# A change to a kernel

A Trainium2 kernel in raw Bass. Each change is traced through the code before it is run; then its result is given, and at the end why.

## The inputs

From the reference program:

~~~python
D_MODEL = 1024
BATCH = 1
SEQ = 256
DEPTH = 2
N_MIXERS = 4
D_FF = 2816
MEM_LEN = 256
X_HEADS = 4
X_HEAD_DIM = 128
X_WIDTH = X_HEADS * X_HEAD_DIM
POOL_WINDOWS = (2, 4, 8, 16)
POOL_GROUPS = len(POOL_WINDOWS)
POOL_GROUP_DIM = D_MODEL // POOL_GROUPS
DIFF_HEAD_DIM = 64
DIFF_HEADS = D_MODEL // (2 * DIFF_HEAD_DIM)
DIFF_QK = DIFF_HEADS * 2 * DIFF_HEAD_DIM
DIFF_V = DIFF_HEADS * 2 * DIFF_HEAD_DIM
Q_BLOCK = 128
MLSTM_HEADS = 4
MLSTM_HEAD_DIM = D_MODEL // MLSTM_HEADS
MLSTM_CONV = 4
MLSTM_CHUNK = 64
GLA_HEADS = 4
GLA_KEY_DIM = D_MODEL // 2 // GLA_HEADS
GLA_VALUE_DIM = D_MODEL // GLA_HEADS
GLA_GATE_RANK = 16
GLA_TAU = 16.0
GLA_CHUNK = 64
NORM_EPS = 1e-6
SUBLN_EPS = 1e-5
POOL_IN = D_MODEL + X_WIDTH
DIFF_IN = 2 * DIFF_QK + DIFF_V + X_WIDTH
MLSTM_IN = 4 * D_MODEL + 2 * MLSTM_HEADS + X_WIDTH
GLA_IN = 2 * GLA_HEADS * GLA_KEY_DIM + 2 * D_MODEL + GLA_GATE_RANK + X_WIDTH
MIX_OUT = D_MODEL + X_WIDTH
DEPTH_2 = 1
HEAD_DIM = 64
MOBA_HEADS = 8
def setup_inputs(seed=0):
    out = dict(first_inputs(seed))
    for name, value in second_inputs(seed + 1).items():
        if name != "x":
            out[name + "_2"] = value
    return out
def setup_inputs(seed=0):
    import zlib
    import numpy as np
    out = dict(_drawn_inputs(seed))
    spreads = {}
    factors = {'mem_norm_g': 6.435,
     'b_ada_2': 3.271,
     'norm_attn_2': 6.142,
     'norm_ffn_2': 6.134,
     'norm_final_2': 2.776}
    for name, (base, spread) in spreads.items():
        noise = np.random.default_rng([zlib.crc32(name.encode()), seed]).standard_normal(out[name].shape)
        drawn = base * np.exp(spread * noise) if base else spread * noise
        out[name] = __import__('jax').numpy.asarray(drawn.astype(out[name].dtype))
    for name, factor in factors.items():
        out[name] = (out[name] * factor).astype(out[name].dtype)
    return out
~~~

## The kernel

This version passes the check below. Parts that the changes do not touch are left out, as marked.

~~~python
import math
import concourse.bass as bass
from concourse import mybir
from contextlib import ExitStack
F32 = mybir.dt.float32
F32R = mybir.dt.float32r
I32 = mybir.dt.int32
U32 = mybir.dt.uint32
ALU = mybir.AluOpType
ACT = mybir.ActivationFunctionType
AX = mybir.AxisListType
D = 1024
T = 256
KT = D // 128
FF = 2816
FT = FF // 128
# ... lines 17 to 28 left out
def program(nc, a, out):
# ... lines 30 to 35 left out
    xt = sb("xt", [128, 2, D])
    ident = sb("ident", [128, 128])
    ones = sb("ones", [128, 128])
    cols = sb("cols", [128, 104])
    modc = sb("modc", [128, 48])
    badac = sb("badac", [128, 48])
    silc = sb("silc", [128, KT])
    eps = sb("eps", [128, 4])
    gmod = sb("gmod", [128, 2 * KT])
# ... lines 45 to 48 left out
    tk = sb("tk", [128, 16])
    M = sb("M", [128, 3072 + 8704])
    WR = sb("WR", [128, 2, 4096], F32, stage_a)
    WH = sb("WH", [128, 2, 2048], F32R, stage_a)
    WL = sb("WL", [128, 2, 2048], F32R, stage_a)
    hTh = sb("hTh", [128, KT, T], F32R, stage_a)
    hTl = sb("hTl", [128, KT, T], F32R, stage_a)
    actH = sb("actH", [128, FT, T], F32R, stage_a)
    actL = sb("actL", [128, FT, T], F32R, stage_a)
# ... lines 58 to 66 left out
    htok1 = sb("htok1", [128, D])
# ... lines 68 to 76 left out
    PX = ctx.enter_context(nc.psum_tensor("PX", [128, 2, 1024], F32))
    PA = [ctx.enter_context(nc.psum_tensor(f"P{i}", [128, 512], F32)) for i in range(4)]
    PXF = PX.rearrange("p a b -> p (a b)")
    P = PA + [PX[:, i // 2, (i % 2) * 512:(i % 2) * 512 + 512] for i in range(4)]
# ... lines 81 to 84 left out
    def view(at, *shape):
        n = math.prod(shape)
        v = M[:, at:at + n]
        if len(shape) == 1:
            return v
        names = "abcd"[:len(shape)]
        return v.rearrange(f"p ({' '.join(names)}) -> p {' '.join(names)}",
                           **dict(zip(names[1:], shape[1:])))
    NT = view(0, KT, T)
# ... lines 94 to 97 left out
    MX = 3072
# ... lines 99 to 128 left out
    sqj, xgj = view(0, 2, D), view(MX + 2048, 2, D)
    g1row = adaS[:].rearrange("p a b -> p (a b)")
    gtmp, gsqj = view(0, 4, 512), view(2048, 4, 512)
# ... lines 132 to 136 left out
    sks = [view(0, 16, 128), view(MX + 2048, 16, 128)]
# ... lines 138 to 140 left out
    pQ = view(MX, 4, 2, T)
# ... lines 142 to 144 left out
    skT = view(MX + 4096, 16, 128)
# ... lines 146 to 150 left out
    CALL_AT = {n: c + 2 for c, n in enumerate(CHOSEN)}
# ... lines 152 to 154 left out
    skin = view(MX + 6144, 16, 128)
    skw = view(MX + 6144, 2, 128)
    candw = view(MX + 6144, 256)
    hot = view(MX + 6144, 16, 16)
    gfin = view(MX + 6144, D)
    eidx = view(MX + 8192, 256).bitcast(I32)
    gate = view(MX + 8448, 2, 8, 16)
    gatec = view(MX + 8448, 256)
# ... lines 163 to 169 stand in the diff
        on_ready on_hi on_lo ik_sq ik_ss ik_std ik_ready idx_products idx_relu idx_summed masked_ready iota_ready pen_ready bias_landed
        sk_landed sk_tr sk_ready htok_tr htok_ready htok_moved sk_scores s_ready gdiff_ready gexp_ready gate_ready
        index_ready dots_ready gelu_ready coef_ready diag_ready v_used g2_diag g2_tr g2_ready gfin_landed
        update_done shifted_ready sqs_ready rstd_made xf_ready fss_ready fstd_ready y_ready stored peer_free""".split()
    S = {n: sem(n) for n in names}
# ... lines 175 to 180 left out
    def raw(slot, kind, h, part):
        r = WR[:, slot, :]
        if kind == "cols":
            return r.rearrange("p (k n) -> p k n", k=KT)[:, 4 * part:4 * part + 4, h * 256:h * 256 + 256]
# ... lines 185 to 199 left out
    phases = {}
# ... lines 201 to 205 left out
        phases[name] = dict(U=state["U"], C=c0, n=n, nc=len(chunks) - c0)
        state["U"] += n
    def cols_phase(name, w, starts, index=False):
        def add():
# ... lines 210 to 272 left out
    X_AFTER = {n: 4 * (i + 1) for i, n in enumerate(
        ["down00", "pool_out", "down01", "down10", "diff_out", "down11", "final", "out2"])}
    ATT = dict(mem0=0, mem1=4, diff=8, moba=16, dsa=24)
    NORMS = dict(up00=(0, G_NORM, 0), mem=(1, G_MEM, 1), pool_in=(2, G_NORM + 8, 2), up01=(3, G_NORM + 16, 3),
                 up10=(4, G_NORM + 24, 4), diff_in=(5, G_NORM + 32, 5), up11=(6, G_NORM + 40, 6), final=(7, G_FIN, None),
                 in2=(8, None, 7), wq=(9, None, 8))
    def operands(name):
        if name == "pool_in":
            return actH[:, 12:12 + KT], actL[:, 12:12 + KT]
        return hTh, hTl
# ... lines 283 to 285 left out
    TURNS = dict(up00=0, pool_in=1, up01=2, up10=3, diff_in=4, up11=5, in2=6, wq=7)
    X_FOR = dict(pool_in="down00", up01="pool_out", up10="down01", diff_in="down10", up11="diff_out")
    def turn_bank(name, pair):
        if name.startswith("up"):
# ... lines 290 to 295 stand in the diff
    diff_posted = {o: phases["diff_in"]["E"] + j + 1 for j, o in enumerate(DIFF_ORDER)}
    def heads_of(kind):
        if kind in ("mem0", "mem1"):
            l = int(kind[3])
            xq = xq1 if l else xq0
            return [dict(a=ATT[kind] + h, qk=[(xq[:, h], memK[:, l, h])], v=lambda s, h=h: memV[:, l, s, h * 128:h * 128 + 128],
                         scale=128.0 ** -0.5, base=4, rows=(0, 128), tile=8 + h, diff=False) for h in range(4)]
# ... lines 303 to 305 left out
    PAIRS = 8
    PAIR_SUM = [slice(0, 128), slice(128, W2)]
# ... lines 308 to 310 left out
    for i, (name, h) in enumerate([("down00", 2), ("down00", 5), ("pool_out", 0), ("pool_out", 2), ("down01", 0), ("down01", 3),
                                   ("down10", 0), ("down10", 3), ("diff_in", 10), ("down11", 0), ("down11", 1), ("down11", 2)]):
        ADA[(name, h)] = i
    ADA_BANK = dict(diff_in=P[2])
# ... lines 315 to 351 left out
    def _(sp):
        sp.dma_start(xt[:], a["x"][0].rearrange("(a p) n -> p a n", p=128)).then_inc(S["x_landed"], 16)
# ... lines 354 to 362 left out
        def load(c):
            kind, n, parts, special = chunks[c]
            if c >= 2:
                sp.wait_ge(S["lo_ready"], last_half[c - 2] + 1)
# ... lines 367 to 417 left out
        chain = Chain(pool, S["pool_chain"])
# ... lines 419 to 492 left out
            nc.gpsimd.tensor_scalar(bias1[:, h % 2], dist[:], -(2.0 ** -(h + 1)), None, ALU.mult).then_inc(S["bias_ready"], 1)
# ... lines 494 to 498 left out
            nc.gpsimd.tensor_scalar(bias1[:, h % 2], dist[:], -(2.0 ** -(h + 1)), None, ALU.mult).then_inc(S["bias_ready"], 1)
# ... lines 500 to 542 left out
    def _(pe):
        mm = nc.tensor.matmul
        def product(o, wh, wl, xh, xl, first, last, skip=False):
# ... lines 546 to 548 left out
        def cols_half(U, u, E, e, wait_bank=True, pieces=None, between=None, name=None):
            xh, xl = operands(name)
            pe.wait_ge(S["lo_part"], U + 1)
            if wait_bank:
                pe.wait_ge(S["bank_free"], E - 1)
            order = [(b, k) for b in range(2) for k in range(KT)]
            if pieces is not None:
                order = [(b, k) for k in range(KT) for b in range(2)]
            for i, (b, k) in enumerate(order):
                if i == (KT if pieces is None else 4) and between:
                    between()
                if i == (4 if pieces is None else 8):
                    pe.wait_ge(S["lo_ready"], U + 1)
                if pieces is not None and i % 4 == 0:
                    pe.wait_ge(S["hl_ready"], 4 * pieces + k // 2 + 1)
                c = k * 256 + b * 128
                last = product(P[bank0(name) + e][:, b * 256:b * 256 + 256], WH[:, u, c:c + 128], WL[:, u, c:c + 128],
                               xh[:, k], xl[:, k], k == 0 and (b == 0 or pieces is None), k == KT - 1, pieces is not None)
            last.then_inc(S["half_used"], 1)
        def values_half(U, E, name=None):
# ... lines 569 to 572 left out
            for t in range(2):
                o = P[4 + e][:, t * 256:t * 256 + 256]
                for k in range(KT):
# ... lines 576 to 578 left out
                    xh, xl = ah[:, k, t * 128:t * 128 + 128], al[:, k, t * 128:t * 128 + 128]
# ... lines 580 to 583 left out
        def rows_half(U, kt0, first, last_half, then=None, middle=None, bank3=None):
            pe.wait_ge(S["lo_part"], U + 1)
            def one(kk, q, t):
                k, w = kt0 + kk, slice(kk * 1024 + q * 512, kk * 1024 + q * 512 + 512)
                o, xh, xl = P[2 * t + q][:], actH[:, k, t * 128:t * 128 + 128], actL[:, k, t * 128:t * 128 + 128]
# ... lines 589 to 630 left out
        def turn_scaled(name, src):
            for pair in range(4):
                for kk in range(2):
                    k = 2 * pair + kk
                    for t in range(2):
                        o, x = turned(name, k)[:, t * 128:t * 128 + 128], src[:, t, k * 128:k * 128 + 128]
                        last = mm(o, x, tdiag[:, t], start=True, stop=True)
                last.then_inc(S["x_tr"], 1)
# ... lines 639 to 643 left out
        def ada(name, h):
# ... lines 645 to 652 left out
            bank = ADA_BANK.get(name, P[7])
# ... lines 654 to 660 left out
        def first_halves(name, n, before=None):
# ... lines 662 to 665 left out
        def up_product(u, e, h, kk, t):
            k, o = 4 * h + kk, P[4 + (e + t) % 4][:]
            w = slice(kk * 512, kk * 512 + 512)
            xh, xl = hTh[:, k, t * 128:t * 128 + 128], hTl[:, k, t * 128:t * 128 + 128]
# ... lines 670 to 687 left out
                            last.then_inc(S["tile_done"], 1)
# ... lines 689 to 709 left out
            last.then_inc(S["tile_done"], 1)
# ... lines 711 to 930 left out
        U, E = p["U"] + 1, p["E"] + 1
        u, o = U % 2, P[bank0("in2") + E % 2]
        pe.wait_ge(S["lo_ready"], U + 1)
        pe.wait_ge(S["bank_free"], E - 1)
# ... lines 935 to 937 left out
        for t in range(2):
            for k in range(KT):
                w = slice(k * 256 + 128, k * 256 + 132)
                xh, xl = hTh[:, k, t * 128:t * 128 + 128], hTl[:, k, t * 128:t * 128 + 128]
# ... lines 942 to 945 left out
        last.then_inc(S["half_used"], 1)
        half("in2", 2)
        pe.wait_ge(S["ik_sq"], 1)
        mm(P[6][:, 0:T], ones[:], relu2[:, 0], start=True, stop=True).then_inc(S["ik_ss"], 1)
        half("in2", 3)
        pe.wait_ge(S["g1_diag"], 1)
        for k in range(KT):
            last = mm(P[2 + k // 4][:, (k % 4) * 128:(k % 4) * 128 + 128], ones[:], adaW[:, k], start=True, stop=True)
        last.then_inc(S["g1_tr"], 1)
# ... lines 955 to 964 left out
        def pair_scores(i):
            a = ATT["moba"] + i
            pe.wait_ge(S["logits_ready"], a)
            pe.wait_ge(S["bank_free"], p["E"] + 4 + 3 * (i // 2))
# ... lines 969 to 986 left out
        def pair_weighted(i):
            a = ATT["moba"] + i
            pe.wait_ge(S["pt_ready"], a + 1)
            pe.wait_ge(S["bank_free"], p["E"] + 5 + 3 * (i // 2))
            for c in range(2):
                r, h = slice(64 * c, 64 * c + 64), 2 * i + c
                mm(P[7][r, T:2 * T], hV[:, 0, h * 64:h * 64 + 64], PTP[:, a % 2, c * T:c * T + T], start=True, stop=False,
                   skip_group_check=True)
                last = mm(P[7][r, T + 128:2 * T], hV[:, 1, h * 64:h * 64 + 64], PTP[:, a % 2, 2 * T + c * 128:2 * T + c * 128 + 128],
                          start=False, stop=True, skip_group_check=True)
            last.then_inc(S["o_done"], 1)
        def out2_half(v):
            pe.wait_ge(S["o_ready"], ATT["moba"] + 2 * v + 2)
            rows_half(phases["out2"]["U"] + v, 2 * v, v == 0, False)
        def out2_last():
            U = phases["out2"]["U"] + 3
            pe.wait_ge(S["lo_ready"], U + 1)
# ... lines 1004 to 1018 stand in the diff
            ahead, behind = around(i)
            if i == 0:
                half("in2", ahead[0])
            if i + 1 < PAIRS:
# ... lines 1023 to 1027 left out
            if i in OUT2_SLOTS:
                if OUT2_SLOTS[i] == 0:
                    pe.wait_ge(S["bank_free"], p["E"] + 14)
                    pe.wait_ge(S["g1_ready"], 2)
                out2_half(OUT2_SLOTS[i])
            for j in behind:
                half("in2", j)
# ... lines 1035 to 1068 stand in the diff
            pe.wait_ge(S["diag_ready"], r * 4 + (n + 1))
            for i in range(NG):
                for q in range(2):
                    last = mm(P[2 * t + q][:], diag[:, n % 2, i], rows_uv(n)[:, i, D + q * 512:D + q * 512 + 512],
                              start=n % GROUPS == 0 and i == 0, stop=n % GROUPS == GROUPS - 1 and i == NG - 1, skip_group_check=True)
# ... lines 1074 to 1084 stand in the diff
                experts(n)
        subkey_scores(7)
        pe.wait_ge(S["bank_free"], p["E"] + p["n"])
        experts(9)
        pe.wait_ge(S["g2_diag"], 1)
        for k in range(KT):
            last = mm(P[4 + k // 4][:, (k % 4) * 128:(k % 4) * 128 + 128], ones[:], g2d[:, k], start=True, stop=True)
# ... lines 1092 to 1100 left out
    def _(act):
        copy = ACT.Copy
        def split(U):
            if U >= len(half_of):
                return
            c, h = half_of[U]
            kind = chunks[c][0]
            if U >= 2:
                act.wait_ge(S["half_used"], U - 1)
            act.wait_ge(raw_landed[c % 2], slot_loads[c])
            for part in range(2):
                nc.scalar.activation(split_view(WH, U % 2, kind, part), raw(c % 2, kind, h, part), copy)\
                    .then_inc(S["hi_ready" if part else "hi_part"], 1)
        def split_loop(U, r):
            c, h = half_of[U]
            act.wait_ge(S["half_used"], r * 4 + (U - 1))
            act.wait_ge(raw_landed[c % 2], r * 32 + slot_loads[c])
            for part in range(2):
                nc.scalar.activation(split_view(WH, U % 2, "pair", part), raw(c % 2, "pair", h, part), copy)\
                    .then_inc(S["hi_ready" if part else "hi_part"], 1)
        def late_norm(name):
            n, gain, m = NORMS[name]
            i, xh = TURNS[name], operands(name)[0]
            def high(q):
                act.wait_ge(S["x_tr"], 4 * i + q + 1)
                for k in (2 * q, 2 * q + 1):
                    last = nc.scalar.activation(xh[:, k], turned(name, k), copy, scale=cols[:, gain + k:gain + k + 1])
                last.then_inc(S["hh_ready"], 1)
            def square(t):
                last = nc.scalar.activation(sqj[:, t], xt[:, t], ACT.Square, accum_out=ssum[:, t:t + 1])
                if t:
                    last.then_inc(S["sum_ready"], 1)
# ... lines 1133 to 1137 left out
            if name in X_FOR:
                act.wait_ge(S["x_ready"], X_AFTER[X_FOR[name]])
# ... lines 1140 to 1149 left out
            act.wait_ge(S["sum_ready"], i + 1)
            nc.scalar.activation(rtok, ssum, ACT.Sqrt, bias=eps[:, 0:1], scale=1.0 / D).then_inc(S["std_ready"], 1)
        def scale_row(n):
            act.wait_ge(S["row_made"], n + 1)
            nc.scalar.activation(rstd[:], P[2][:, 0:T], copy).then_inc(S["row_ready"], 1)
        def late_std(name):
            act.wait_ge(S["ss_ready"], 1)
            nc.scalar.activation(rstd[:], P[6][:, 0:T], ACT.Sqrt, bias=eps[:, 0:1], scale=1.0 / D)\
                .then_inc(S["std_ready"], 1)
# ... lines 1159 to 1164 left out
            nc.scalar.activation(tiles, bank[:], copy).then_inc(S["act_hi"], 1)
# ... lines 1166 to 1174 left out
                act.wait_ge(S["tile_done"], c0 + c + 1)
# ... lines 1176 to 1189 left out
                    act.wait_ge(S["tile_done"], r * 2 + (c0 + c + 1))
# ... lines 1191 to 1203 left out
        def attention(units, dense, late=lambda i: None):
            def exps(x):
# ... lines 1206 to 1214 left out
                for j in range(2):
                    last = nc.scalar.activation(LB[:, a % 2, j], LB[:, a % 2, j], ACT.Exp, bias=nmax(a, j), scale=1.0,
                                                accum_out=rsum(a, j))
# ... lines 1218 to 1235 left out
            def result(x):
                a = x["a"]
                act.wait_ge(S["o_done"], a + 1)
                if x["diff"]:
# ... lines 1240 to 1245 left out
                    for t in range(2):
                        last = nc.scalar.activation(junk[:, t], otok[:, h, t], ACT.Square, scale=r0s[:, 2 * h + t:2 * h + t + 1],
                                                    accum_out=ssd[:, 2 * h + t:2 * h + t + 1])
# ... lines 1249 to 1361 left out
        for n, (q, t) in enumerate(QUARTERS):
            c = slice(q * 512, q * 512 + 512)
            act.wait_ge(S["x_ready"], X_AFTER["down11"] - 3 + n)
            nc.scalar.activation(sqj[:, t, c], xt[:, t, c], ACT.Square, accum_out=fsums[:, 0, q, t:t + 1])
            act.wait_ge(S["xg_ready"], n + 1)
            last = nc.scalar.activation(xgj[:, t, c], xg[:, t, c], ACT.Square, accum_out=fsums[:, 1, q, t:t + 1])
        last.then_inc(S["fin_sums"], 1)
        act.wait_ge(S["fin_m"], 1)
        nc.scalar.activation(tk[:, 10:12], tk[:, 8:10], ACT.Sqrt).then_inc(S["std_ready"], 1)
        nc.scalar.activation(tk[:, 12:14], tk[:, 0:2], ACT.Sqrt, bias=eps[:, 0:1], scale=1.0 / D).then_inc(S["std_ready"], 1)
        split(phases["in2"]["U"] + 1)
        def shifted_high(name, gains, shift):
            for q in range(4):
                act.wait_ge(S["x_tr"], 4 * TURNS[name] + q + 1)
                for k in (2 * q, 2 * q + 1):
                    last = nc.scalar.activation(hTh[:, k], turned(name, k), ACT.Identity, bias=modc[:, shift + k:shift + k + 1],
                                                scale=gmod[:, gains + k:gains + k + 1])
                last.then_inc(S["hh_ready"], 1)
# ... lines 1380 to 1383 left out
        act.wait_ge(S["bank_free"], p["E"] + 2)
        nc.scalar.activation(relu2[:, 0], ikraw[:, 0:T], ACT.Square).then_inc(S["ik_sq"], 1)
        split(p["U"] + 4)
        act.wait_ge(S["ik_ss"], 1)
        nc.scalar.activation(rstd[:], P[6][:, 0:T], ACT.Sqrt, bias=eps[:, 0:1], scale=1.0 / 128).then_inc(S["ik_std"], 1)
        for k in range(KT):
            last = nc.scalar.activation(adaW[:, k], ident[:], copy, scale=modc[:, 16 + k:17 + k])
        last.then_inc(S["g1_diag"], 1)
# ... lines 1392 to 1399 left out
        act.wait_ge(S["g1_tr"], 1)
        for q in range(2):
            nc.scalar.activation(g1row[:, q * 512:q * 512 + 512], P[2 + q][:], copy).then_inc(S["g1_ready"], 1)
# ... lines 1403 to 1418 left out
        def pair_pt(i):
# ... lines 1420 to 1422 left out
            nc.scalar.activation(PTP[:, a % 2], PXF[:, 1024:1024 + 2 * W2], copy).then_inc(S["pt_ready"], 1)
        def pair_result(i):
            act.wait_ge(S["o_done"], ATT["moba"] + i + 1)
            nc.scalar.activation(actH[:, i], P[7][:, T:2 * T], copy).then_inc(S["o_hi"], 1)
        pair_exps(0)
        for i in range(PAIRS + 1):
            if i < PAIRS:
                pair_normalise(i)
            if i >= 4:
                pair_result(i - 1)
            if i + 1 < PAIRS:
                pair_exps(i + 1)
# ... lines 1435 to 1440 stand in the diff
                pair_result(i - 1)
            for j in behind:
# ... lines 1443 to 1469 stand in the diff
        def gate_exps(n):
            act.wait_ge(S["gdiff_ready"], n + 1)
            t, h = ALL_CALLS[n]
            nc.scalar.activation(gate[:, t, h], gate[:, t, h], ACT.Exp).then_inc(S["gexp_ready"], 1)
        def experts(n, r=0):
# ... lines 1475 to 1482 left out
            for i in range(NG):
                last = nc.scalar.activation(diag[:, g, i], ident[:], copy, scale=coef8[:, g, i:i + 1])
# ... lines 1485 to 1507 left out
        for q in range(2):
            nc.scalar.activation(P[4 + q][:], htok1[:, q * 512:q * 512 + 512], copy).then_inc(S["htok_moved"], 1)
        def variance(t):
            nc.scalar.activation(small[:, 50:51], eps[:, 0:1], ACT.Sqrt)
            for q in range(2):
                act.wait_ge(S["xf_ready"], 2 * t + q + 1)
                nc.scalar.activation(tmpf[:, q * 512:q * 512 + 512], xt[:, t, q * 512:q * 512 + 512], ACT.Square,
                                     accum_out=small[:, 44 + q:45 + q]).then_inc(S["fss_ready"], 1)
# ... lines 1516 to 1532 left out
    def _(dve):
        chain = Chain(dve, S["dve_chain"])
        tt, ts, stt = nc.vector.tensor_tensor, nc.vector.tensor_scalar, nc.vector.scalar_tensor_tensor
        def split(U):
            if U >= len(half_of):
                return
            c, h = half_of[U]
            kind = chunks[c][0]
            for part in range(2):
                dve.wait_ge(S["hi_ready" if part else "hi_part"], U + 1)
                tt(split_view(WL, U % 2, kind, part), raw(c % 2, kind, h, part), split_view(WH, U % 2, kind, part).bitcast(F32), ALU.subtract)\
                    .then_inc(S["lo_ready" if part else "lo_part"], 1)
        def split_part(U, part):
            c, h = half_of[U]
            kind = chunks[c][0]
            dve.wait_ge(S["hi_ready" if part else "hi_part"], U + 1)
            tt(split_view(WL, U % 2, kind, part), raw(c % 2, kind, h, part), split_view(WH, U % 2, kind, part).bitcast(F32), ALU.subtract)\
                .then_inc(S["lo_ready" if part else "lo_part"], 1)
# ... lines 1551 to 1556 left out
        def shifted_low(name, gains, shift):
            m = NORMS[name][2]
            for q in range(4):
                dve.wait_ge(S["hh_ready"], 4 * m + q + 1)
                for k in (2 * q, 2 * q + 1):
                    last = ts(NT[:, k], turned(name, k), gmod[:, gains + k:gains + k + 1], modc[:, shift + k:shift + k + 1],
                              ALU.mult, ALU.add)
                last.then_inc(S["shifted_ready"], 1)
                dve.wait_ge(S["shifted_ready"], 4 * (name == "wq") + q + 1)
                tt(hTl[:, 2 * q:2 * q + 2], NT[:, 2 * q:2 * q + 2], hTh[:, 2 * q:2 * q + 2].bitcast(F32), ALU.subtract)\
                    .then_inc(S["hl_ready"], 1)
        def token_scales(r):
            tt(tdiag, ident[:].unsqueeze(1).broadcast_to([128, 2, 128]), r.unsqueeze(2).broadcast_to([128, 2, 128]), ALU.mult)\
                .then_inc(S["rdiag"], 1)
        def col(at):
            return lambda k: cols[:, at + k:at + k + 1]
        def late_lo(name, q):
            _, gain, m = NORMS[name]
            xh, xl = operands(name)
# ... lines 1576 to 1585 left out
        def post_scaled(U, E, dst, bank=4):
# ... lines 1587 to 1589 left out
        def post_values(U, E, dst, bank=4):
# ... lines 1591 to 1594 left out
        def post_copy(U, E, dst, bank=4):
            dve.wait_ge(S["half_used"], U + 1)
            nc.vector.tensor_copy(dst, P[bank + E % 2][:].rearrange("p (a b) -> p a b", a=2)).then_inc(S["bank_free"], 1)
# ... lines 1598 to 1607 left out
        updates = []
        def add_update(U, gain, after=None):
            n = 3 * len(updates)
            updates.append(U)
            def update(q, t):
# ... lines 1613 to 1617 left out
                if gain is None:
                    tmp = gtmp[:, 2 * q + t]
# ... lines 1620 to 1660 left out
        def ffn(i, f, after=None, between=None):
            p = phases[f"up{i}{f}"]
            U, E, c0 = p["U"], p["E"], CHUNKS * (2 * i + f)
            def product(n, e, t, c):
                dve.wait_ge(S["sil_ready"], n + t + 1)
                if t == 0:
                    dve.wait_ge(S["act_tr"], c)
                stt(PRD[:, t], P[4 + (e + t) % 4][:, T:2 * T], rtok[:, t:t + 1], SIL[:, t], ALU.mult, ALU.mult).then_inc(S["bank_free"], 1)
            def lo_act(c, bank, lo, hi):
                dve.wait_ge(S["act_hi"], c + 1)
                tt(lo, bank[:], hi.bitcast(F32), ALU.subtract).then_inc(S["act_lo"], 1)
# ... lines 1672 to 1682 left out
            for t in range(2):
                dve.wait_ge(S["sil_ready"], 2 * c0 + t + 1)
                if c0 and t == 0:
                    dve.wait_ge(S["act_tr"], c0)
                stt(PRD[:, t], P[4 + (E + t) % 4][:, T:2 * T], rtok[:, t:t + 1], SIL[:, t], ALU.mult, ALU.mult).then_inc(S["bank_free"], 1)
# ... lines 1688 to 1705 left out
            add_update(p["U"] + p["n"], 0.5, after)
        def mix_lo(g):
            dve.wait_ge(S["mix_hi"], g + 1)
            tt(actL[:, 2 * g:2 * g + 2], ptmp[:, 2 * g:2 * g + 2], actH[:, 2 * g:2 * g + 2].bitcast(F32), ALU.subtract)\
                .then_inc(S["mix_lo"], 1)
# ... lines 1711 to 1717 stand in the diff
            for h in hs:
                nc.vector.max_index(i16[:, h, 0:8], v16[:, h, 0:8], sk[:, h])
            for h in hs:
                last = nc.vector.match_replace(skw[:, h % 2], v16[:, h, 0:8], sk[:, h], TAKEN)
# ... lines 1722 to 1728 left out
        def choose(t, h):
            wide = [128, 16, 16]
            nc.vector.tensor_copy(i16f[:, 2 * h:2 * h + 2], i16[:, 2 * h:2 * h + 2])
            chain(tt(cand[:, h], v16[:, 2 * h].unsqueeze(2).broadcast_to(wide), v16[:, 2 * h + 1].unsqueeze(1).broadcast_to(wide), ALU.add))
# ... lines 1733 to 1737 left out
            tt(gate[:, t, h], gs[:, h], gs[:, h, 0:1].broadcast_to([128, 16]), ALU.subtract).then_inc(S["gdiff_ready"], 1)
# ... lines 1739 to 1749 left out
            stt(eidx[:, at:at + 16], ps[:, 0], float(128), ps[:, 1], ALU.mult, ALU.add).then_inc(S["index_ready"], 1)
# ... lines 1751 to 1757 left out
        def attention(units, dense, late=lambda i: None):
            def logits(x):
# ... lines 1760 to 1763 left out
                if x["diff"]:
                    dve.wait_ge(S["bias_ready"], x["head"] + 1)
                    stt(panels(a), PX[:, 0].rearrange("p (c n) -> p c n", c=2)[:, :, 0:W2], 0.125,
                        bias1[:, x["head"] % 2].unsqueeze(1).broadcast_to([128, 2, W2]), ALU.mult, ALU.add).then_inc(S["logits_ready"], 1)
# ... lines 1768 to 1778 left out
            def rsums(x):
# ... lines 1780 to 1787 left out
                else:
                    nc.vector.reciprocal(st[:, rb(a) + 8:rb(a) + 10], st[:, rb(a) + 4:rb(a) + 6]).then_inc(S["rsum_ready"], 1)
# ... lines 1790 to 1816 left out
        nc.vector.tensor_copy(badac[:], P[2][:, 128:176]).then_inc(S["bank_free"], 4)
# ... lines 1818 to 1984 left out
        for t in range(2):
            ts(xt[:, t], xg[:, t], tk[:, 12 + t:13 + t], None, ALU.mult).then_inc(S["x_ready"], 2)
# ... lines 1987 to 1993 left out
        dve.wait_ge(S["half_used"], p["U"] + 2)
        nc.vector.tensor_copy(ikraw[:, 0:T + 8], P[bank0("in2") + (p["E"] + 1) % 2][:, 0:T + 8]).then_inc(S["bank_free"], 1)
# ... lines 1996 to 2000 left out
        tt(iK, ikraw[:, 0:T], rstd[:], ALU.mult).then_inc(S["ik_ready"], 1)
# ... lines 2002 to 2015 left out
        def topk(i):
# ... lines 2017 to 2025 left out
            if i == TOPK // 8 - 1:
                for t in range(2):
                    ts(pen[:, PAIR_SUM[t]], work[:, t, seen[t]], TAKEN / 2, NEG, ALU.is_gt, ALU.mult).then_inc(S["pen_ready"], 1)
        def pair_logits(i):
# ... lines 2030 to 2034 left out
            else:
                dve.wait_ge(S["bias_ready"], 8 + i - 3)
# ... lines 2037 to 2042 left out
        def pair_sums(i):
            a = ATT["moba"] + i
            dve.wait_ge(S["exp_done"], a + 1)
            nc.vector.reciprocal(st[:, rb(a) + 8:rb(a) + 12], st[:, rb(a) + 4:rb(a) + 8]).then_inc(S["rsum_ready"], 1)
        def pair_result(i):
            dve.wait_ge(S["o_hi"], 8 + i + 1)
            tt(actL[:, i], P[7][:, T:2 * T], actH[:, i].bitcast(F32), ALU.subtract).then_inc(S["o_ready"], 1)
        pair_logits(0)
        for i in range(PAIRS + 1):
            if i < PAIRS:
                pair_sums(i)
            if i + 1 < PAIRS:
                pair_logits(i + 1)
            for n in range(3 * i, 3 * i + 3):
                if n < TOPK // 8:
                    topk(n)
# ... lines 2059 to 2064 stand in the diff
                split(phases["out2"]["U"] + OUT2_SLOTS[i] + 2)
            for j in behind:
# ... lines 2067 to 2079 stand in the diff
            if n >= 2:
                dve.wait_ge(S["gelu_ready"], r * 4 + (n - 1))
            for i in range(NG):
                dve.wait_ge(uv_landed[ring(n)][i], r * 16 + 16 * turn(n))
                last = nc.vector.tensor_tensor_reduce(out=u[:, i, 0:D], in0=u[:, i, 0:D], in1=HTOK[n // GROUPS], scale=1.0, scalar=0.0,
                                                      op0=ALU.mult, op1=ALU.add, accum_out=dots[:, g, i:i + 1])
# ... lines 2086 to 2090 left out
            tt(coef8[:, g], gel8[:, g], gt, ALU.mult).then_inc(S["coef_ready"], 1)
# ... lines 2092 to 2094 left out
            if n in SORTED:
                subkeys(*SORTED[n])
            if n in CALL_AT:
                choose(*ALL_CALLS[CALL_AT[n]])
# ... lines 2099 to 2110 stand in the diff
            if j == 3:
                gates(1)
            for n in U_AFTER.get(j, ()):
                experts(n)
# ... lines 2115 to 2119 left out
        def add_experts(t):
# ... lines 2121 to 2123 left out
            for q in range(2):
                c = slice(q * 512, q * 512 + 512)
                chain(tt(tmpf[:, c], P[2 * t + q][:], g2bc[:, c], ALU.mult))
                tt(xt[:, t, c], xt[:, t, c], tmpf[:, c], ALU.add).then_inc(S["xf_ready"], 1)
        def finish(t):
            dve.wait_ge(S["fstd_ready"], t + 1)
            chain(nc.vector.reciprocal(small[:, 48 + t:49 + t], small[:, 46 + t:47 + t]))
            for q in range(2):
                c = slice(q * 512, q * 512 + 512)
                stt(xt[:, t, c], xt[:, t, c], small[:, 48 + t:49 + t], gfin[:, c], ALU.mult, ALU.mult).then_inc(S["y_ready"], 1)
# ... lines 2134 to 2167 left out
~~~

## The check

Each version is built for the chip and then run in the instruction-level simulator with its race detector on. The run must end, and the outputs must be finite and agree with the reference within bounds. A version can fail by a data race, a semaphore race, a deadlock, NaN or inf, wrong values, a read of memory that it has not written, or a refusal by the build. The simulator fills memory that was never written with NaN and refuses most reads of bytes that still belong to an earlier tile. The race detector takes semaphore waits and drains, with what follows from them, as order. Queue order serves between TensorE's matmuls and transposes, except in the row-tile case below; on another engine it does not order a compute instruction's write after an earlier compute instruction's read, whatever the distance. It also counts as data races, when nothing orders them, two engines on one PSUM bank and 32-partition quadrant, reads included; two matmuls from different row tiles of one tiling mode into one bank and quadrant; and two Pool instructions in which different Q7 cores both read or both write the same 16 partitions, the cores being counted from each operand's start partition. A wait on an engine's compute instruction covers its earlier compute instructions. Most reads of SBUF or PSUM bytes last written under another tensor's name are refused, padding included.

## Change 1, to the kernel above

~~~diff
--- before.py
+++ after.py
@@ -163,7 +163,7 @@
     G_NORM, G_MEM, G_POOL, G_ATT, G_FFN, G_C, G_FIN, G_DIFF = 0, 48, 56, 64, 72, 80, 88, 96
     names = """x_landed mem_landed rows_landed rel_spread rel_landed rel_stored iden_ready const_ready x_tr mem_tr mem_in
         cols_tr cols_ready silc_ready hi_ready lo_ready half_used bank_free sq_ready ss_ready std_ready
-        hn_ready hh_ready hl_ready sil_ready tile_done hi_part lo_part act_tr act_hi act_lo x_ready sum_ready rdiag row_made row_ready rows_scaled grow_landed xg_ready fin_sums fin_m g1_diag g1_tr g1_ready uv_copied dve_chain pool_chain ada_landed ada_sum
+        hn_ready hh_ready hl_ready sil_ready tile_done hi_part lo_part act_tr act_hi act_lo x_ready sum_ready rdiag row_made row_ready rows_scaled tile_used qtok_ready qtok_turned tile_posted first_scores first_out grow_landed xg_ready fin_sums fin_m g1_diag g1_tr g1_ready uv_copied dve_chain pool_chain ada_landed ada_sum
         ada_done mod_ready gmod_ready lam_landed lam_ready lam_exp neglam_ready inv_ready pad_ready band_ready band_done pool_hi pool_lo
         group_done mix_hi mix_lo score_done logits_ready neg_max exp_done rsum_ready prob_ready
         diffp_ready tr_done pt_ready o_done o_hi o_ready bias_ready dist_ready osq_ready oss_ready ostd_ready
@@ -290,6 +290,14 @@
             E = phases[name]["E"]
             return P[4 + (E + 2 + pair) % 4] if pair < 2 else P[pair - 2]
         return P[dict(pool_in=(6, 7, 0, 1), diff_in=(4, 5, 6, 7), in2=(4, 5, 6, 7), wq=(0, 1, 2, 3))[name][pair]]
+    def turned_tile(t, k):
+        return P[TILE_BANKS[t][k // 2]][:, (k % 2) * 128:(k % 2) * 128 + 128]
+    LAST_ORDER = [(0, 0), (1, 0), (0, 1), (1, 1)]
+    WQ_U, WQ_E = phases["wq"]["U"], phases["wq"]["E"]
+    TILE_BANKS = [(6, 7, 4, 5), (0, 1, 3, 4 + (WQ_E + 1) % 2)]
+    QT = P[1]
+    rows_t = [view(MX + 1024, KT, 128), view(1024, KT, 128)]
+    qtok = view(MX + 512, 256)
     def turned(name, k):
         return turn_bank(name, k // 2)[:, (k % 2) * T:(k % 2) * T + T]
     LAM_INIT = 0.8 - 0.6 * math.exp(-0.3 * 1)
@@ -1004,15 +1012,14 @@
             for kk in range(2):
                 k = 6 + kk
                 pe.wait_ge(S["o_ready"], ATT["moba"] + k + 1)
-                for q in range(2):
-                    for t in range(2):
-                        w = slice(kk * 1024 + q * 512, kk * 1024 + q * 512 + 512)
-                        o, xh, xl = P[2 * t + q][:], actH[:, k, t * 128:t * 128 + 128], actL[:, k, t * 128:t * 128 + 128]
-                        mm(o, xh, WH[:, U % 2, w], start=False, stop=False)
-                        mm(o, xh, WL[:, U % 2, w], start=False, stop=False)
-                        last = mm(o, xl, WH[:, U % 2, w], start=False, stop=kk == 1)
-                        if kk and not (q and t):
-                            last.then_inc(S["update_done"], 1)
+                for q, t in LAST_ORDER:
+                    w = slice(kk * 1024 + q * 512, kk * 1024 + q * 512 + 512)
+                    o, xh, xl = P[2 * t + q][:], actH[:, k, t * 128:t * 128 + 128], actL[:, k, t * 128:t * 128 + 128]
+                    mm(o, xh, WH[:, U % 2, w], start=False, stop=False)
+                    mm(o, xh, WL[:, U % 2, w], start=False, stop=False)
+                    last = mm(o, xl, WH[:, U % 2, w], start=False, stop=kk == 1)
+                    if kk and not (q and t):
+                        last.then_inc(S["update_done"], 1)
             last.then_inc(S["half_used"], 1)
         pair_scores(0)
         for i in range(PAIRS + 1):
@@ -1035,34 +1042,69 @@
             if i < PAIRS:
                 pair_transposes(i)
         out2_last()
-        pe.wait_ge(S["rdiag"], 3)
-        turn_scaled("wq", xt)
-        def subkey_columns():
-            pe.wait_ge(S["sk_landed"], 16)
-            for q, b in enumerate((7, 0, 1, 2)):
+        def turn_tile(t):
+            for n in range(2):
+                pe.wait_ge(S["rows_scaled"], 4 + 2 * t + n + 1)
+                for k in range(4 * n, 4 * n + 4):
+                    last = nc.tensor.transpose(turned_tile(t, k), xgj[:, t, k * 128:k * 128 + 128], ident[:])
+                    if k % 2:
+                        last.then_inc(S["x_tr"], 1)
+        def subkey_columns(q, bank):
+            for k in range(4):
+                last = nc.tensor.transpose(bank[:, k * 128:k * 128 + 128], skin[:, 4 * q + k], ident[:])
+            last.then_inc(S["sk_tr"], 1)
+        def rows_of_h(t):
+            pe.wait_ge(S["hl_ready"], 32 + 4 * t + 4)
+            for n in range(2):
                 for k in range(4):
-                    last = nc.tensor.transpose(P[b][:, k * 128:k * 128 + 128], skin[:, 4 * q + k], ident[:])
-                last.then_inc(S["sk_tr"], 1)
-        def rows_of_h():
-            pe.wait_ge(S["shifted_ready"], 8)
-            pe.wait_ge(S["sk_ready"], 4)
-            for n, b in enumerate((6, 7, 1, 2)):
-                for k in range(4):
-                    last = nc.tensor.transpose(P[b][:, k * 128:k * 128 + 128],
-                                               NT[:, 4 * (n % 2) + k, (n // 2) * 128:(n // 2) * 128 + 128], ident[:])
+                    last = nc.tensor.transpose(P[(6, 0)[t] + n][:, k * 128:k * 128 + 128], rows_t[t][:, 4 * n + k], ident[:])
                 last.then_inc(S["htok_tr"], 1)
+        def first_tile():
+            U = WQ_U
+            pe.wait_ge(S["lo_ready"], U + 1)
+            for k in range(KT):
+                if k % 2 == 0:
+                    pe.wait_ge(S["hl_ready"], 32 + k // 2 + 1)
+                w = slice(k * 256, k * 256 + 256)
+                xh, xl = hTh[:, k, 0:128], hTl[:, k, 0:128]
+                mm(QT[:, 0:256], xh, WH[:, U % 2, w], start=(k == 0), stop=False)
+                mm(QT[:, 0:256], xh, WL[:, U % 2, w], start=False, stop=False)
+                last = mm(QT[:, 0:256], xl, WH[:, U % 2, w], start=False, stop=(k == KT - 1))
+            last.then_inc(S["tile_used"], 1)
+            pe.wait_ge(S["qtok_ready"], 1)
+            for b in range(2):
+                last = nc.tensor.transpose(QT[:, 256 + b * 128:256 + b * 128 + 128], qtok[:, b * 128:b * 128 + 128], ident[:])
+            last.then_inc(S["qtok_turned"], 1)
+            pe.wait_ge(S["tile_posted"], 1)
+            pe.wait_ge(S["sk_ready"], 1)
+            pe.wait_ge(S["x_ready"], X_AFTER["out2"])
+            scores_of(0, 0).then_inc(S["first_scores"], 1)
+        def scores_of(j, t):
+            for b in range(2):
+                last = mm(P[2 + j % 2][:, t * 256 + b * 128:t * 256 + b * 128 + 128], pQ[:, j % 4, b, t * 128:t * 128 + 128],
+                          skT[:, 2 * j + b], start=True, stop=True)
+            return last
+        pe.wait_ge(S["sk_landed"], 16)
+        pe.wait_ge(S["x_ready"], X_AFTER["out2"] - 3)
+        subkey_columns(0, P[0])
+        turn_tile(0)
+        first_tile()
+        rows_of_h(0)
+        subkey_columns(1, P[3])
+        pe.wait_ge(S["sk_ready"], 1)
+        subkey_columns(2, P[0])
+        subkey_columns(3, P[1])
+        pe.wait_ge(S["sk_ready"], 4)
+        turn_tile(1)
         p = phases["wq"]
         def subkey_scores(j):
-            if j == 0:
-                pe.wait_ge(S["sk_ready"], 4)
+            pe.wait_ge(S["bank_free"], p["E"] + j + 1)
+            if j == 1:
                 pe.wait_ge(S["htok_ready"], 2)
-            pe.wait_ge(S["bank_free"], p["E"] + j + 1)
             if j >= 2:
                 pe.wait_ge(S["s_ready"], j - 1)
-            for t in range(2):
-                for b in range(2):
-                    last = mm(P[2 + j % 2][:, t * 256 + b * 128:t * 256 + b * 128 + 128], pQ[:, j % 4, b, t * 128:t * 128 + 128],
-                              skT[:, 2 * j + b], start=True, stop=True)
+            for t in (0, 1) if j else (1,):
+                last = scores_of(j, t)
             last.then_inc(S["sk_scores"], 1)
         def experts(n, r=0):
             t = n // GROUPS
@@ -1074,11 +1116,10 @@
                 last.then_inc(S["v_used"], 1)
         for j in range(8):
             U, E = p["U"] + j, p["E"] + j
-            cols_half(U, U % 2, E, E % 2, pieces=None if j else NORMS["wq"][2],
+            cols_half(U, U % 2, E, E % 2, pieces=None if j else NORMS["wq"][2] + 1,
                       between=(lambda: subkey_scores(0)) if j == 1 else None)
             if j == 0:
-                subkey_columns()
-                rows_of_h()
+                rows_of_h(1)
             if j > 1:
                 subkey_scores(j - 1)
             for n in V_AFTER.get(j, ()):
@@ -1435,6 +1476,10 @@
             ahead, behind = around(i)
             for j in ahead:
                 split(phases["in2"]["U"] + j + 2)
+            if i == 6:
+                act.wait_ge(S["bias_ready"], 8 + PAIRS - 4)
+                act.dma_start(skin, a["peer_subkeys_2"][0].rearrange("h q n d -> n (h q) d")).then_inc(S["sk_landed"], 16)
+                nc.scalar.activation(tk[:, 15:16], eps[:, 0:1], ACT.Sqrt)
             if i in OUT2_SLOTS:
                 split(phases["out2"]["U"] + OUT2_SLOTS[i] + 2)
             if 1 <= i < 4:
@@ -1443,27 +1488,48 @@
                 split(phases["in2"]["U"] + j + 2)
             if i < PAIRS:
                 pair_pt(i)
-        split(phases["out2"]["U"] + 5)
-        nc.scalar.activation(tk[:, 15:16], eps[:, 0:1], ACT.Sqrt)
-        for n, (q, t) in enumerate(((0, 0), (0, 1), (1, 0), (1, 1))):
-            act.wait_ge(S["x_ready"], X_AFTER["out2"] - 3 + n)
-            last = nc.scalar.activation(gsqj[:, n], xt[:, t, q * 512:q * 512 + 512], ACT.Square,
-                                        accum_out=tk[:, 8 + n:9 + n])
-        last.then_inc(S["fin_sums"], 1)
-        act.dma_start(skin, a["peer_subkeys_2"][0].rearrange("h q n d -> n (h q) d")).then_inc(S["sk_landed"], 16)
-        act.wait_ge(S["fin_m"], 2)
-        nc.scalar.activation(tk[:, 4:6], tk[:, 0:2], ACT.Sqrt, bias=eps[:, 0:1], scale=1.0 / D).then_inc(S["std_ready"], 1)
-        shifted_high("wq", 8, 24)
-        for q, b in enumerate((7, 0, 1, 2)):
+        def squares(t):
+            for q in range(2):
+                act.wait_ge(S["x_ready"], X_AFTER["out2"] - 3 + 2 * t + q)
+                last = nc.scalar.activation(gsqj[:, q], xt[:, t, q * 512:q * 512 + 512], ACT.Square,
+                                            accum_out=tk[:, 8 + 2 * t + q:9 + 2 * t + q])
+            last.then_inc(S["fin_sums"], 1)
+        def tile_std(t):
+            act.wait_ge(S["fin_m"], 2 + t)
+            nc.scalar.activation(tk[:, 4 + t:5 + t], tk[:, t:t + 1], ACT.Sqrt, bias=eps[:, 0:1], scale=1.0 / D).then_inc(S["std_ready"], 1)
+        def subkeys_out(q, bank):
             act.wait_ge(S["sk_tr"], q + 1)
-            nc.scalar.activation(skT[:, 4 * q:4 * q + 4].rearrange("p a b -> p (a b)"), P[b][:], copy).then_inc(S["sk_ready"], 1)
-        for n, b in enumerate((1, 2)):
+            nc.scalar.activation(skT[:, 4 * q:4 * q + 4].rearrange("p a b -> p (a b)"), bank[:], copy).then_inc(S["sk_ready"], 1)
+        def tile_high(t):
+            for q in range(4):
+                act.wait_ge(S["x_tr"], 4 * TURNS["wq"] + 4 * t + q + 1)
+                for k in (2 * q, 2 * q + 1):
+                    last = nc.scalar.activation(hTh[:, k, t * 128:t * 128 + 128], turned_tile(t, k), ACT.Identity,
+                                                bias=modc[:, 24 + k:25 + k], scale=gmod[:, 8 + k:9 + k])
+                last.then_inc(S["hh_ready"], 1)
+        squares(0)
+        tile_std(0)
+        subkeys_out(0, P[0])
+        tile_high(0)
+        squares(1)
+        tile_std(1)
+        act.wait_ge(S["tile_used"], 1)
+        nc.scalar.activation(qtok, QT[:, 0:256], copy).then_inc(S["qtok_ready"], 1)
+        act.wait_ge(S["qtok_turned"], 1)
+        nc.scalar.activation(pQ[:, 0, :, 0:128], QT[:, 256:512].rearrange("p (a b) -> p a b", a=2), copy).then_inc(S["tile_posted"], 1)
+        act.wait_ge(S["first_scores"], 1)
+        nc.scalar.activation(sks[0][:, 0:2].rearrange("p a b -> p (a b)"), P[2][:, 0:256], copy).then_inc(S["first_out"], 1)
+        split(WQ_U + 1)
+        for q, bank in ((1, P[3]), (2, P[0]), (3, P[1])):
+            subkeys_out(q, bank)
+        tile_high(1)
+        for n in range(2):
             act.wait_ge(S["htok_tr"], n + 3)
-            nc.scalar.activation(htok1[:, n * 512:n * 512 + 512], P[b][:], copy).then_inc(S["htok_ready"], 1)
+            nc.scalar.activation(htok1[:, n * 512:n * 512 + 512], P[n][:], copy).then_inc(S["htok_ready"], 1)
         p = phases["wq"]
         def scores_out(j):
             act.wait_ge(S["sk_scores"], j + 1)
-            for t in range(2):
+            for t in (0, 1) if j else (1,):
                 last = nc.scalar.activation(sks[t][:, 2 * j:2 * j + 2].rearrange("p a b -> p (a b)"),
                                             P[2 + j % 2][:, t * 256:t * 256 + 256], copy)
             last.then_inc(S["s_ready"], 1)
@@ -1711,7 +1777,8 @@
         def subkeys(t, j):
             hs = (2 * j, 2 * j + 1)
             sk = sks[t]
-            dve.wait_ge(S["s_ready"], j + 1)
+            if j or t:
+                dve.wait_ge(S["s_ready"], j + 1)
             for h in hs:
                 last = nc.vector.max(v16[:, h, 0:8], sk[:, h])
             chain(last)
@@ -2059,6 +2126,8 @@
             ahead, behind = around(i)
             for j in ahead:
                 half_in2(j)
+            if i == PAIRS:
+                split_part(WQ_U, 0)
             if i >= 1:
                 pair_result(i - 1)
             if i in OUT2_SLOTS and OUT2_SLOTS[i] < 2:
@@ -2067,13 +2136,44 @@
                 half_in2(j)
         p = phases["out2"]
         dve.wait_ge(S["g1_ready"], 2)
-        add_update(p["U"] + p["n"], None)
-        dve.wait_ge(S["fin_sums"], 2)
-        tt(tk[:, 0:2], tk[:, 8:10], tk[:, 10:12], ALU.add).then_inc(S["fin_m"], 1)
-        dve.wait_ge(S["std_ready"], NORMS["wq"][0] + 1)
-        chain(nc.vector.reciprocal(tk[:, 4:6], tk[:, 4:6]))
-        token_scales(tk[:, 4:6])
-        shifted_low("wq", 8, 24)
+        split_part(WQ_U, 1)
+        def last_update(i):
+            q, t = LAST_ORDER[i]
+            if i < 3:
+                dve.wait_ge(S["update_done"], 3 * len(updates) + i + 1)
+            else:
+                dve.wait_ge(S["half_used"], WQ_U)
+            x, tmp = xt[:, t, q * 512:q * 512 + 512], gtmp[:, i]
+            chain(tt(tmp, P[2 * t + q][:], g1row[:, q * 512:q * 512 + 512], ALU.mult))
+            tt(x, x, tmp, ALU.add).then_inc(S["x_ready"], 1)
+        def tile_sum(t):
+            dve.wait_ge(S["fin_sums"], 2 + t)
+            tt(tk[:, t:t + 1], tk[:, 8 + 2 * t:9 + 2 * t], tk[:, 9 + 2 * t:10 + 2 * t], ALU.add).then_inc(S["fin_m"], 1)
+        def tile_rows(t):
+            dve.wait_ge(S["std_ready"], NORMS["wq"][0] + 1 + t)
+            chain(nc.vector.reciprocal(tk[:, 4 + t:5 + t], tk[:, 4 + t:5 + t]))
+            for q in range(2):
+                c = slice(q * 512, q * 512 + 512)
+                ts(xgj[:, t, c], xt[:, t, c], tk[:, 4 + t:5 + t], None, ALU.mult).then_inc(S["rows_scaled"], 1)
+        def tile_low(t):
+            m = 4 * NORMS["wq"][2] + 4 * t
+            c = slice(t * 128, t * 128 + 128)
+            for q in range(4):
+                dve.wait_ge(S["hh_ready"], m + q + 1)
+                for k in (2 * q, 2 * q + 1):
+                    last = ts(rows_t[t][:, k], turned_tile(t, k), gmod[:, 8 + k:9 + k], modc[:, 24 + k:25 + k], ALU.mult, ALU.add)
+                last.then_inc(S["shifted_ready"], 1)
+                dve.wait_ge(S["shifted_ready"], 4 + 4 * t + q + 1)
+                tt(hTl[:, 2 * q:2 * q + 2, c], rows_t[t][:, 2 * q:2 * q + 2], hTh[:, 2 * q:2 * q + 2, c].bitcast(F32), ALU.subtract)\
+                    .then_inc(S["hl_ready"], 1)
+        for i in range(3):
+            last_update(i)
+        tile_sum(0)
+        tile_rows(0)
+        last_update(3)
+        tile_low(0)
+        tile_sum(1)
+        tile_rows(1)
         p = phases["wq"]
         def experts(n, r=0):
             g, u = n % 2, rows_uv(n)
@@ -2099,12 +2199,19 @@
         for j in range(p["n"]):
             if j >= 4:
                 dve.wait_ge(S["sk_scores"], j - 3)
-            post_copy(p["U"] + j, p["E"] + j, pQ[:, j % 4])
-            split(p["U"] + j + 2)
             if j == 0:
+                dve.wait_ge(S["first_out"], 1)
                 subkeys(0, 0)
                 dve.wait_ge(S["iota_ready"], 1)
                 choose(0, 0)
+                tile_low(1)
+                split(p["U"] + 1)
+                dve.wait_ge(S["half_used"], p["U"] + 1)
+                nc.vector.tensor_copy(pQ[:, 0, :, 128:256], P[4 + p["E"] % 2][:].rearrange("p (a b) -> p a b", a=2)[:, :, 128:256])\
+                    .then_inc(S["bank_free"], 1)
+            else:
+                post_copy(p["U"] + j, p["E"] + j, pQ[:, j % 4])
+            split(p["U"] + j + 2)
             if j == 1:
                 dve.wait_ge(S["htok_tr"], 2)
                 gates(0)
~~~

### Trace

1. The hunks in order.
 - Names: six new semaphores, `tile_used` to `first_out`; `rows_scaled` exists already.
 - Tables: `TILE_BANKS`, `QT = P[1]`, and `rows_t` and `qtok` inside `M`.
 - PE: the last out2 half runs in `LAST_ORDER`; the wq turn goes per token tile by `transpose`; `first_tile`, `scores_of` and reordered subkey columns are added; `pieces` becomes 9.
 - ACT: the `skin` DMA moves to moba trip 6; squares, std, high and qtok work go per tile; htok1 comes from P[0] and P[1].
 - DVE: `subkeys(0,0)` drops its `s_ready` wait; `split_part` is used; updates and low parts go per tile; wq trip 0 is rewritten.

2. Columns of `M`. gtmp is 0..2047 and gsqj now uses 2048..3071. pQ is 3072..5119, with slots at 3072, 3584, 4096 and 4608. qtok is 3584..3839 (pQ slot 1). rows_t[0] is 4096..5119 (slots 2 and 3) and rows_t[1] is 1024..2047 (gtmp 2 and 3, sks[0] heads 8 to 15). xgj and sks[1] are 5120..7167, skT is 7168..9215, skin is 9216..11263. All of these lie within 11776. Each overlap needs an order.

3. Out2 tail. `LAST_ORDER` gives (0,0), (1,0), (0,1), (1,1), and the condition `not (q and t)` posts three `update_done`. DVE waits for `3 * len(updates) + i + 1` for i = 0..2, then for `half_used >= WQ_U`. x_ready runs 29, 30, 31, 32. `squares(0)` waits for 29 and 30 (t=0, q=0 and 1), and `squares(1)` for 31 and 32. The order matches on both sides.

4. Does the weight split still happen once per part, in order? ACT splits WQ_U at out2 slot 2, after `half_used >= WQ_U - 1`. DVE's `split_part(WQ_U, 0)` waits for `hi_part`, so the old WL reader is finished. At trip 8 DVE waits there before `pair_result(7)`, while ACT's split needs only PE's out2 half 2, whose o_ready threshold covers pairs 0 to 5. No cycle appears. Part 1 follows the loop. WQ_U+1 is split on ACT after first_out and on DVE in wq trip 0, after `tile_low(1)`. PE's trip 0 needs only WQ_U.

5. Counters. x_tr: 28+4t+q+1, with four posts per tile. hh_ready: 32+4t+q+1. shifted_ready: 4 from in2, then 5..12. hl_ready: 33..36 for tile 0 and 37..40 for tile 1; `pieces` 9 waits for 36+k//2+1, that is 37..40. fin_m is 2 and 3, fin_sums 2 and 3, std_ready 10 and 11. rows_scaled waits are 5..8, which presume four earlier posts; those posts are in lines left out.

6. First-tile banks. `subkey_columns(0, P[0])` waits for x_ready 29, posted after DVE read P[0]. `turn_tile(0)` writes P[6], P[7], P[4], P[5] after rows_scaled 5; DVE reaches that through std_ready, behind all of ACT's moba reads. QT in P[1] was read by `last_update(1)`, which precedes rows_scaled. The product forms tokens by features, ACT copies it to qtok, and PE waits for `qtok_ready` before transposing into columns 256..511 of the same bank. ACT reads that half after `qtok_turned`. The transposes yield features by tokens, which is pQ's layout.

7. First scores. PE waits for tile_posted, sk_ready 1 and x_ready 32, so P[2] has been read out. ACT copies P[2][0:256] into sks[0] heads 0 and 1 and posts first_out. Those bytes were gtmp 0, whose last read posted x_ready 29. When `subkey_scores(0)` later writes P[2][256:512], it waits for `bank_free` p.E+1; DVE posts that after waiting for first_out, so there is no bank conflict. s_ready 1 is posted after the t=1 half, and `subkeys(1, 0)` still waits for it.

8. Does `subkeys(0,0)` destroy subkeys not yet transposed? skw, candw and hot cover 9216..9471, which is skin[0] and skin[1]. Columns 1 to 3 of the PE transposes read skin[4..15], which can still be pending. skin[0..3] was read by `subkey_columns(0)`, before first_scores and so before first_out. The printed scratch is safe; where `cand` lives is left out.

9. Second-tile banks. `rows_of_h(0)` waits for hl_ready 36, so ACT's and DVE's reads of P[6] and P[7] are done. P[3] was freed by x_ready 32, P[0] by sk_ready 1, P[1] by tile_posted. `turn_tile(1)` follows sk_ready 4 and takes P[0], P[1], P[3] and P[4 + (E+1)%2]; the last was read before hl_ready 36. `cols_half` j=0 writes the other of P[4] and P[5]. `rows_of_h(1)` reuses P[0] and P[1] after hl_ready 40. htok0 stays in P[6] and P[7], which nothing printed later overwrites. `subkey_scores(1)` takes the htok_ready 2 wait; V_AFTER's contents are left out.

10. Overlaps from step 2.
 - rows_t[1] over gtmp 3: DVE waits for hh_ready 37, which follows ACT's x_ready 32 wait.
 - rows_t[1] under sks[0] heads 8 and up: ACT waited for htok_tr 4 first.
 - rows_t[0] and qtok under pQ slots 1 to 3: DVE waits for half_used of wq trip 0, which PE posts after those transposes.
 - gsqj is rewritten by `squares(1)` after ACT waited for x_tr, itself behind fin_sums; the repeat write is ordered.

11. Cycle test. DVE: updates 0 to 2, sum, rows, update 3, low 0, sum 1, rows 1, first_out, choose, low 1. ACT: squares 0, std 0, subkeys 0, high 0, squares 1, std 1, qtok, pQ, scores, split, subkeys 1 to 3, high 1. PE: columns 0, tile 0, product, scores, rows, columns 1 to 3, tile 1. Each wait points to something already issued on the other queues. pQ slot 0's second half comes from `cols_half` j=0, columns 128:256 of each block, as shaped.

12. The early skin DMA. At i=6 ACT has passed `pair_exps(7)`, which follows DVE's last logits, and waits for bias_ready 12, the value pair 7 itself needs. Pool and DVE bias users are behind it. Whether PE's remaining moba operands share 9216..11263 is in lines left out. Moving Sqrt there follows the last Exp.

13. Weighing: no printed line yields a fault. The riskiest new access is the early write to 9216..11263, closed for bias by `act.wait_ge(S["bias_ready"], 8 + PAIRS - 4)`; next comes skw over skin, closed by `dve.wait_ge(S["first_out"], 1)`. The residual doubt is hidden placement and the base of four for rows_scaled. The forecast is a pass.

Verdict before the run: it passes the check (chance of passing: 75 in 100).

### Result

The version passed the check. It also gave the right result on a Trainium2 chip.

## Why change 1 passed

A near version failed with a data race:

~~~text
PsumBankConflict: PSUM bank conflict (core 0): DVE READ(PX) and the earlier Activation READ(PX) both use PSUM bank 2, partitions 0-31, and nothing orders them: the earlier instruction is Activation instruction #854 and engine DVE is only synchronized with Activation instructions through #852.
Prior Instruction I-10814 : ACT Activation out=[dt.float32r@hTh_set+768:[[2048, 128], [1, 128]]] in=[dt.float32@PX_set+1408:[[2048, 128], [1, 128]], dt.float32@modc_set+27:[[48, 128], [1, 1]], dt.float32@gmod_set+11:[[16, 128], [1, 1]], 0] func=ActivationFunctionType.Identity  update:S[hh_ready]++1
[cut]
~~~

From that version to this one (the hunks that bear on the fault; 3 others are left out):

~~~diff
--- before.py
+++ after.py
@@ -292,8 +292,10 @@
         return P[dict(pool_in=(6, 7, 0, 1), diff_in=(4, 5, 6, 7), in2=(4, 5, 6, 7), wq=(0, 1, 2, 3))[name][pair]]
     def turned_tile(t, k):
-        return P[(6, 0)[t] + k // 4][:, (k % 4) * 128:(k % 4) * 128 + 128]
+        return P[TILE_BANKS[t][k // 2]][:, (k % 2) * 128:(k % 2) * 128 + 128]
     LAST_ORDER = [(0, 0), (1, 0), (0, 1), (1, 1)]
     WQ_U, WQ_E = phases["wq"]["U"], phases["wq"]["E"]
-    QT = P[4 + (WQ_E + 1) % 2]
+    TILE_BANKS = [(6, 7, 4, 5), (0, 1, 3, 4 + (WQ_E + 1) % 2)]
+    QT = P[1]
+    rows_t = [view(MX + 1024, KT, 128), view(1024, KT, 128)]
     qtok = view(MX + 512, 256)
     def turned(name, k):
@@ -1046,5 +1048,6 @@
                 for k in range(4 * n, 4 * n + 4):
                     last = nc.tensor.transpose(turned_tile(t, k), xgj[:, t, k * 128:k * 128 + 128], ident[:])
-                last.then_inc(S["x_tr"], 2)
+                    if k % 2:
+                        last.then_inc(S["x_tr"], 1)
         def subkey_columns(q, bank):
             for k in range(4):
@@ -2159,8 +2162,8 @@
                 dve.wait_ge(S["hh_ready"], m + q + 1)
                 for k in (2 * q, 2 * q + 1):
-                    last = ts(NT[:, k, c], turned_tile(t, k), gmod[:, 8 + k:9 + k], modc[:, 24 + k:25 + k], ALU.mult, ALU.add)
+                    last = ts(rows_t[t][:, k], turned_tile(t, k), gmod[:, 8 + k:9 + k], modc[:, 24 + k:25 + k], ALU.mult, ALU.add)
                 last.then_inc(S["shifted_ready"], 1)
                 dve.wait_ge(S["shifted_ready"], 4 + 4 * t + q + 1)
-                tt(hTl[:, 2 * q:2 * q + 2, c], NT[:, 2 * q:2 * q + 2, c], hTh[:, 2 * q:2 * q + 2, c].bitcast(F32), ALU.subtract)\
+                tt(hTl[:, 2 * q:2 * q + 2, c], rows_t[t][:, 2 * q:2 * q + 2], hTh[:, 2 * q:2 * q + 2, c].bitcast(F32), ALU.subtract)\
                     .then_inc(S["hl_ready"], 1)
         for i in range(3):
~~~

The easiest place to break is the overlap of `tile_high` and `tile_low`. ACT posts `hh_ready` after each pair of k; DVE then reads that pair through `turned_tile` while ACT, with only an `x_tr` wait, may read the next pair. Nothing orders the two reads, so consecutive pairs need different banks. `TILE_BANKS = [(6, 7, 4, 5), (0, 1, 3, 4 + (WQ_E + 1) % 2)]` indexed by `k // 2` gives each pair of a tile its own bank.

The near version used `P[(6, 0)[t] + k // 4]`, two pairs per bank. Its message names the ACT read at PX offset 1408, with modc+27, gmod+11 and hTh+768: tile 0, k = 3, in P[6], which starts at 1024. DVE was ordered only through Activation #852, likely the k = 1 read that ended pair 0; #854 is k = 3. The DVE instruction is not named; it is likely the pair-0 `ts` in `tile_low(0)`, reading P[6].

The same table makes the finer `x_tr` posts safe: PE may write pair q+1 while ACT reads pair q, again in different banks. The message states the rule, and the Trainium skill's PSUM page agrees: two engines on one bank and quadrant collide, reads against reads included, and on trn2 colliding reads mostly return wrong data.

The trace in hindsight. The forecast was right. Steps 6 and 9 came nearest: they ordered each bank's old readers before the new writes. No step tested ACT's reads against DVE's within one tile, nor PE's next write against ACT's read after the finer `x_tr` posts. That is the risk `TILE_BANKS` closes, so the pass was reached without its main reason. Step 5's base of four for `rows_scaled`, step 4's slots, step 8's `cand`, step 9's `V_AFTER` and step 12's placement of moba operands rested on left-out lines. The pass settles the `rows_scaled` count and shows no checker fault from the others.

To carry over. When ACT and DVE both read a transposed PSUM tile and hand over pair by pair, check that the pair ACT may already be reading lies in a different bank from the pair DVE reads, since read against read on one bank and quadrant also conflicts.
